# A change to a kernel

A Trainium2 kernel in raw Bass. Each change is traced through the code before it is run; then its result is given, and at the end why.

## The inputs

From the reference program:

~~~python
D_MODEL = 1024
BATCH = 1
SEQ = 256
DEPTH = 2
N_HEADS = 8
HEAD_DIM = 64
V_HEAD_DIM = 2 * HEAD_DIM
ATTN_QK_W = N_HEADS * 2 * HEAD_DIM
ATTN_V_W = N_HEADS * V_HEAD_DIM
Q_BLOCK = 128
CONV_W = 1024
CONV_K = 3
NUM_BUCKETS = 32
MAX_DISTANCE = 128
FF_DENSE = 2816
N_EXPERTS = 8
TOP_K = 2
FF_EXPERT = 3584
RMS_EPS = 1e-6
IN_W = 2 * ATTN_QK_W + ATTN_V_W + 3 * CONV_W + 2 * D_MODEL
N_DENSE_LAYERS = (DEPTH + 1) // 2
N_MOE_LAYERS = DEPTH // 2
kernel_name = "hybrid_diffattn_shortconv_moe_trunk"
_drawn_inputs = setup_inputs
def setup_inputs(seed: int = 0) -> dict:
    key = jax.random.key(seed)
    ks = jax.random.split(key, 17)
    f32 = jnp.float32
    nrm = lambda k, shape, s: (jax.random.normal(k, shape, f32) * s)
    x = jax.random.normal(ks[0], (BATCH, SEQ, D_MODEL), f32)
    rel_bias = nrm(ks[1], (NUM_BUCKETS, N_HEADS), 0.5)
    mix_norm_g = 1.0 + nrm(ks[2], (DEPTH, D_MODEL), 0.02)
    w_in = nrm(ks[3], (DEPTH, D_MODEL, IN_W), D_MODEL ** -0.5)
    lam_qk = nrm(ks[4], (DEPTH, 4, HEAD_DIM), 0.1)
    subln_g = 1.0 + nrm(ks[5], (DEPTH, V_HEAD_DIM), 0.02)
    conv_w = nrm(ks[6], (DEPTH, CONV_K, CONV_W), CONV_K ** -0.5)
    w_o_attn = nrm(ks[7], (DEPTH, ATTN_V_W, D_MODEL), ATTN_V_W ** -0.5)
    w_o_conv = nrm(ks[8], (DEPTH, CONV_W, D_MODEL), CONV_W ** -0.5)
    w_o = nrm(ks[9], (DEPTH, D_MODEL, D_MODEL), D_MODEL ** -0.5)
    ffn_norm_g = 1.0 + nrm(ks[10], (DEPTH, D_MODEL), 0.02)
    dense_w_gate_up = nrm(ks[11], (N_DENSE_LAYERS, D_MODEL, 2 * FF_DENSE), D_MODEL ** -0.5)
    dense_w_down = nrm(ks[12], (N_DENSE_LAYERS, FF_DENSE, D_MODEL), FF_DENSE ** -0.5)
    router_w = nrm(ks[13], (N_MOE_LAYERS, D_MODEL, N_EXPERTS), D_MODEL ** -0.5)
    expert_w_gate_up = nrm(ks[14], (N_MOE_LAYERS, N_EXPERTS, D_MODEL, 2 * FF_EXPERT), D_MODEL ** -0.5)
    expert_w_down = nrm(ks[15], (N_MOE_LAYERS, N_EXPERTS, FF_EXPERT, D_MODEL), FF_EXPERT ** -0.5)
    final_norm_g = 1.0 + nrm(ks[16], (D_MODEL,), 0.02)
    return {"x": x, "rel_bias": rel_bias, "mix_norm_g": mix_norm_g, "w_in": w_in,
            "lam_qk": lam_qk, "subln_g": subln_g, "conv_w": conv_w,
            "w_o_attn": w_o_attn, "w_o_conv": w_o_conv, "w_o": w_o,
            "ffn_norm_g": ffn_norm_g, "dense_w_gate_up": dense_w_gate_up,
            "dense_w_down": dense_w_down, "router_w": router_w,
            "expert_w_gate_up": expert_w_gate_up, "expert_w_down": expert_w_down,
            "final_norm_g": final_norm_g}
def setup_inputs(seed=0):
    import zlib
    import numpy as np
    out = dict(_drawn_inputs(seed))
    spreads = {}
    factors = {}
    for name, (base, spread) in spreads.items():
        noise = np.random.default_rng([zlib.crc32(name.encode()), seed]).standard_normal(out[name].shape)
        drawn = base * np.exp(spread * noise) if base else spread * noise
        out[name] = __import__('jax').numpy.asarray(drawn.astype(out[name].dtype))
    for name, factor in factors.items():
        out[name] = (out[name] * factor).astype(out[name].dtype)
    return out
~~~

## The kernel

This version passes the check below. Parts that the changes do not touch are left out, as marked.

~~~python
import math
from contextlib import ExitStack
import concourse.bass as bass
from concourse import mybir
P = 128
F32 = mybir.dt.float32
F32R = mybir.dt.float32r
I32 = mybir.dt.int32
ALU = mybir.AluOpType
ACT = mybir.ActivationFunctionType
AX = mybir.AxisListType.X
D = 1024
SEQ = 256
TT = SEQ // P
KC = D // P
HEADS = 8
# ... lines 17 to 19 left out
DEPTH = 2
FF = 2816
FE = 3584
EXPERTS = 8
# ... lines 24 to 27 left out
FFW = 256
FSTEPS = FF // FFW
MSTEPS = FE // CHUNK
SLOTS = 3
COLS = EXPERTS + SLOTS + 1
LINE = 384
BIG = 1e30
MIX_HALVES = 44
DENSE_HALVES = 3 * FSTEPS
# ... lines 37 to 40 left out
MOE0 = 2 * MIX_HALVES + DENSE_HALVES
# ... lines 42 to 82 left out
def build(nc, x, rel_bias, mix_norm_g, w_in, lam_qk, subln_g, conv_w, w_o_attn, w_o_conv, w_o,
# ... lines 84 to 86 left out
    with ExitStack() as ctx:
        def sb(name, shape, dt=F32):
            return ctx.enter_context(nc.sbuf_tensor(name, shape, dt))
        def sem(name):
            return ctx.enter_context(nc.semaphore(name))
# ... lines 92 to 94 left out
        X = sb("X", [P, TT, D])
# ... lines 96 to 102 left out
        cT_hi = sb("cT_hi", [P, KC * SEQ], F32R)
# ... lines 104 to 113 left out
        bias = sb("bias", [P, HEADS, LINE])
# ... lines 115 to 122 stand in the diff
        gsub = sb("gsub", [P, DEPTH, P])
# ... lines 124 to 127 left out
        nmax = sb("nmax", [P, 4])
# ... lines 129 to 147 stand in the diff
            return buf[:, :].rearrange("p (k t) -> p k t", t=SEQ)
# ... lines 149 to 154 left out
        hrow, merged = tok_d(q_buf), tok_d(q_buf)
        qT, kT = k_tok(q_buf), k_tok(k_buf)
        v_rows, sig_attn, sig_conv = tok_d(v_buf), tok_d(k_buf), tok_d(v_buf)
        gain = yT[:, :]
# ... lines 159 to 162 left out
        pick_r = cT_hi[:, 1536:1792].rearrange("p (t j) -> p t j", t=TT)
        spread_r = cT_hi[:, 1792:2048].rearrange("p (t j) -> p t j", t=TT)
        pick = prob[:, 0, 0:256].rearrange("p (t j) -> p t j", t=TT)
        xg_hi, xg_lo = hT_hi[:, 0:D], hT_lo[:, 0:D]
        hr_hi, hr_lo = tok_d(aT_hi), tok_d(aT_lo)
        x_in, relb_in, bucket_in, lam_in, sub_in, conv_in, rtr_in, gain_in = (
            sem(n) for n in ("x_in", "relb_in", "bucket_in", "lam_in", "sub_in", "conv_in", "rtr_in", "gain_in"))
# ... lines 170 to 173 left out
        const_ready = sem("const_ready")
# ... lines 175 to 178 left out
        pool_step = sem("pool_step")
        x_new = sem("x_new")
        ss_ready, hrow_ready, norm_ps = sem("ss_ready"), sem("hrow_ready"), sem("norm_ps")
        hT_hi_ready, hT_lo_ready = sem("hT_hi_ready"), sem("hT_lo_ready")
# ... lines 183 to 189 left out
        sig_ready, mT_hi_ready, mT_lo_ready = sem("sig_ready"), sem("mT_hi_ready"), sem("mT_lo_ready")
        d_silu, d_rows, d_turn, d_hi, d_lo = sem("d_silu"), sem("d_rows"), sem("d_turn"), sem("d_hi"), sem("d_lo")
        rtr_hi_ready, rtr_lo_ready, hr_hi_ready, hr_lo_ready = (
# ... lines 193 to 202 stand in the diff
            if n >= RAW:
# ... lines 204 to 206 left out
        def split_hi(act, n, cyc=0):
            act.wait_ge(landed[n % RAW], 16 * (n // RAW + 1) + 16 * cyc)
            if n >= SPLIT:
                act.wait_ge(half_used, n - SPLIT + 1 + RAW * cyc)
            act.activation(w_hi[:, n % SPLIT, :], w_raw[:, n % RAW, :], ACT.Copy).then_inc(hi_ready, 1)
        def split_lo(dve, n, cyc=0):
            dve.wait_ge(hi_ready, n + 1 + RAW * cyc)
            dve.tensor_tensor(w_lo[:, n % SPLIT, :], w_raw[:, n % RAW, :], w_hi[:, n % SPLIT, :],
                              ALU.subtract).then_inc(lo_ready, 1)
# ... lines 216 to 277 left out
        block = ctx.enter_context(nc.Block())
# ... lines 279 to 345 left out
        def _(pool):
            pool.memset(ident[:, :], 0.0).then_inc(pool_step, 1)
            pool.memset(ones[:, :], 1.0).then_inc(pool_step, 1)
            pool.memset(uT[:, :, :], 0.0).then_inc(pool_step, 1)
            pool.wait_ge(pool_step, 3)
            pool.affine_select(out=ident[:, :], in_=ident[:, :], compare_op=ALU.not_equal, fill=1.0, base=0,
# ... lines 352 to 361 stand in the diff
                act.wait_ge(line_ps, h + 1)
                act.activation(bias[:, h, :], bank[4 + h % 4][:, 0:LINE], ACT.Copy).then_inc(line_sb, 1)
# ... lines 364 to 381 left out
            def next_gain(q, source):
                act.wait_ge(hrow_ready, 2 * q)
                act.wait_ge(cT_lo_ready, q + 1)
                act.dma_start(gain, source.partition_broadcast(P)).then_inc(gain_in, 16)
# ... lines 386 to 393 stand in the diff
                        next_gain(3, ffn_norm_g[1])
                        act.dma_start(rtr[:, :].rearrange("p (k e) -> p k e", e=EXPERTS),
                                      router_w[0].rearrange("(k p) e -> p k e", p=P)).then_inc(rtr_in, 16)
# ... lines 397 to 469 left out
            def dense():
# ... lines 471 to 482 left out
                with act.Fori(0, (FSTEPS - 1) // 2) as it:
                    for i in range(2):
# ... lines 485 to 489 left out
                        split_hi(act, n + 4, it)
                        act.wait_ge(half_used, n + 2 + RAW * it)
                        silu(m)
# ... lines 493 to 515 stand in the diff
                def silu(b, m):
                    act.wait_ge(e_rows, MSTEPS * b + m + 1)
                    act.activation(part[:, 0:CHUNK], bank[0][:, :], ACT.Silu).then_inc(e_silu, 1)
# ... lines 519 to 532 stand in the diff
                    act.wait_ge(spread_ps, b + 1)
                    act.activation(spread_r, bank[7][:, 0:SEQ].rearrange("p (t j) -> p t j", t=TT),
                                   ACT.Copy).then_inc(spread_ready, 1)
                    act.activation(gate[:, :], bank[7][:, SEQ:SEQ + 1], ACT.Copy).then_inc(spread_ready, 1)
                    with act.Fori(1, MSTEPS) as m:
# ... lines 538 to 542 left out
                        act.wait_ge(half_used, MOE0 + 8 + RAW * cm)
                        silu(b, m)
# ... lines 545 to 551 stand in the diff
            norm_hi(0)
# ... lines 553 to 561 left out
            norm_sums(3)
# ... lines 563 to 570 stand in the diff
                act.activation(part[:, :], X[:, t, :], ACT.Square, accum_out=ssq[:, t:t + 1]).then_inc(ss_ready, 1)
                act.wait_ge(ss_ready, 8 + t + 1)
        @block.vector
        def _(dve):
            count = [0]
            def chain(ins):
                count[0] += 1
                ins.then_inc(dve_step, 1)
                dve.wait_ge(dve_step, count[0])
# ... lines 580 to 599 stand in the diff
                    for g in range(2):
# ... lines 601 to 604 left out
            def mixer(layer):
                n0 = MIX0[layer]
                for s in range(MIX_HALVES + 1):
# ... lines 608 to 610 left out
                    for kind, i in jobs:
                        if kind == "scores":
                            for m in range(2):
# ... lines 614 to 616 left out
                                chain(dve.tensor_tensor(prob[:, m, :], bank[4 + m][:, 0:LINE], bias[:, i, :],
                                                        ALU.add))
# ... lines 619 to 626 stand in the diff
                        banks = [bank[2 * (u % 2) + t] for t in range(TT)]
# ... lines 628 to 658 left out
                    for kind, i in jobs:
# ... lines 660 to 667 left out
                        if kind == "scores":
# ... lines 669 to 680 left out
                            for t, c0, c1 in ((0, 0, P), (1, P, LINE)):
                                dve.scalar_tensor_tensor(out=wgt[:, c0:c1], in0=prob[:, 1, c0:c1],
                                                         scalar=recip[:, 2 * t + 1:2 * t + 2], in1=wgt[:, c0:c1],
                                                         op0=ALU.mult, op1=ALU.add).then_inc(wgt_ready, 1)
# ... lines 685 to 697 stand in the diff
                            dve.tensor_tensor(k_tok(aT_lo)[:, i, :], bank[6][:, 0:SEQ], k_tok(aT_hi)[:, i, :],
                                              ALU.subtract).then_inc(aT_lo_ready, 1)
                        if kind == "turn_u":
                            dve.wait_ge(uT_ready, 2 * (2 * layer + i) + 2)
                            for tap in (2, 1, 0):
                                for c in range(4):
                                    w = convT[:, layer, tap, 4 * i + c:4 * i + c + 1]
                                    src = uT[:, c, tap:tap + SEQ]
                                    if tap == 2:
                                        ins = dve.tensor_scalar(yTv[:, c, :], src, w, None, ALU.mult)
                                    else:
                                        ins = dve.scalar_tensor_tensor(out=yTv[:, c, :], in0=src, scalar=w,
# ... lines 710 to 730 left out
            def dense():
# ... lines 732 to 757 left out
                for t in range(TT):
                    for hf in range(2):
# ... lines 760 to 844 stand in the diff
                        dve.tensor_copy(dst, bank[b][:, :]).then_inc(xg_dve, 1)
                def take_y(b):
                    for hf in range(2):
                        dve.wait_ge(y_hi_ready, 2 * b + hf + 1)
                        dve.scalar_tensor_tensor(out=y_lo[:, CHUNK * hf:CHUNK * (hf + 1)], in0=bank[4 + hf][:, :],
                                                 scalar=gate[:, 0:1], in1=y_hi[:, CHUNK * hf:CHUNK * (hf + 1)],
                                                 op0=ALU.mult, op1=ALU.subtract).then_inc(y_lo_ready, 1)
# ... lines 852 to 858 stand in the diff
                    dve.wait_ge(e_silu, MSTEPS * b + m + 1)
                    dve.wait_ge(e_lo, MSTEPS * b + m + 1)
                    dve.tensor_tensor(rows[:, 0:CHUNK], bank[1][:, :], part[:, 0:CHUNK], ALU.mult).then_inc(e_rows, 1)
# ... lines 862 to 885 stand in the diff
                        cm = c + m - 1
                        split_lo(dve, MOE0 + 6, cm)
                        turn_lo(b, m - 1)
                        for i in range(7, 11):
                            split_lo(dve, MOE0 + i, cm)
                        gated(b, m)
# ... lines 892 to 897 stand in the diff
            chain(dve.memset(relb[NBUCKETS:64, :], -BIG))
# ... lines 899 to 936 left out
        def _(pe):
# ... lines 938 to 1033 left out
            def dense():
# ... lines 1035 to 1069 left out
                with pe.Fori(0, (FSTEPS - 1) // 2) as it:
                    for i in range(2):
                        m = 2 * it + 1 + i
                        gate_up(n0 + 2 + 3 * i, it)
                        down(n0 + 4 + 3 * i, it, m - 1)
# ... lines 1075 to 1084 stand in the diff
                                      lo[:, k, P * t:P * t + P], rtr_hi[:, e], rtr_lo[:, e], k == 0, k == KC - 1)
# ... lines 1086 to 1101 stand in the diff
                        for c in range(4):
                            for t in range(TT):
                                k = k0 + c
                                ins = pe.matmul(bank[b][:, P * c:P * c + P], src[:, t, P * k:P * k + P], pick_r[:, t, :],
                                                start=t == 0, stop=t == TT - 1)
                        ins.then_inc(gather_ps, 1)
# ... lines 1108 to 1121 left out
                def down(n, cyc, b, m):
                    pe.wait_ge(e_lo, MSTEPS * b + m + 2)
                    for i in range(2):
                        pe.wait_ge(lo_ready, n + i + 1 + RAW * cyc)
                        for j in range(2):
                            whi, wlo = half_parts(n + i, 2, j)
                            at = slice(P * (2 * i + j), P * (2 * i + j) + P)
                            for hf in range(2):
                                cols = slice(CHUNK * hf, CHUNK * (hf + 1))
                                ins = product(pe, bank[4 + hf][:, :], ffT_hi[:, at], ffT_lo[:, at],
                                              whi[:, cols], wlo[:, cols], False, False)
                        ins.then_inc(half_used, 1)
                def scatter(b, i):
                    t, hf = i // 2, i % 2
                    bk = (6, 7, 3, 6)[i]
                    if i == 3:
                        pe.wait_ge(x_add, 4 * b + 1)
                    cols = slice(CHUNK * hf, CHUNK * (hf + 1))
# ... lines 1140 to 1182 stand in the diff
                    scatter(blocks, i)
            pe.wait_ge(const_ready, 4)
# ... lines 1185 to 1222 left out
~~~

## The check

Each version is built for the chip and then run in the instruction-level simulator with its race detector on. The run must end, and the outputs must be finite and agree with the reference within bounds. A version can fail by a data race, a semaphore race, a deadlock, NaN or inf, wrong values, a read of memory that it has not written, or a refusal by the build. The simulator fills memory that was never written with NaN and refuses most reads of bytes that still belong to an earlier tile.

## Change 1, to the kernel above

~~~diff
--- before.py
+++ after.py
@@ -115,8 +115,7 @@
         ident = sb("ident", [P, P])
         before = sb("before", [P, P])
         ones = sb("ones", [P, P])
-        iota_j = sb("iota_j", [P, P])
-        iota_e = sb("iota_e", [P, EXPERTS])
+        iota_1 = sb("iota_1", [P, P])
         zero_r = sb("zero_r", [P, CHUNK], F32R)
         relb = sb("relb", [64, HEADS])
         relb_bc = sb("relb_bc", [64, P])
@@ -129,19 +128,35 @@
         psum_row = sb("psum_row", [P, 4])
         recip = sb("recip", [P, 4])
         ssq = sb("ssq", [P, 2])
-        nw = [sb(f"nw{i}", [P, 2]) for i in range(3)]
+        nw = [sb(f"nw{i}", [P, 2]) for i in range(2)]
         nwi = sb("nwi", [P, 2], I32)
         rtr = sb("rtr", [P, KC * EXPERTS])
         rtr_hi = sb("rtr_hi", [P, KC * EXPERTS], F32R)
         rtr_lo = sb("rtr_lo", [P, KC * EXPERTS], F32R)
-        rt = sb("rt", [P, 16, TT, EXPERTS])
-        rs = sb("rs", [P, 12, TT])
-        posb = sb("posb", [P, TT, COLS])
-        cwb = sb("cwb", [P, TT, COLS])
+        beats = sb("beats", [P, TT, EXPERTS, EXPERTS])
+        ties = sb("ties", [P, TT, EXPERTS, EXPERTS])
+        earlier = sb("earlier", [P, EXPERTS, EXPERTS])
+        rank = sb("rank", [P, TT, EXPERTS])
+        chosen = sb("chosen", [P, 2, TT, EXPERTS])
+        picked = sb("picked", [P, 2, TT, EXPERTS])
+        mask = sb("mask", [P, TT, EXPERTS])
+        first = sb("first", [P, TT, EXPERTS])
+        beyond = sb("beyond", [P, TT, EXPERTS])
+        top = sb("top", [P, 2, TT])
+        gap = sb("gap", [P, TT])
+        places = sb("places", [P, 3, EXPERTS])
+        over = sb("over", [P, EXPERTS])
+        count_a = sb("count_a", [P, EXPERTS])
+        count_b = sb("count_b", [P, EXPERTS])
+        slot_no = sb("slot_no", [P, SLOTS, EXPERTS])
+        slot_of = sb("slot_of", [P, SLOTS, EXPERTS])
+        src = sb("src", [P, 5, EXPERTS])
+        terms = sb("terms", [P, 5, SLOTS, EXPERTS])
+        found = sb("found", [P, 5, SLOTS])
+        seats = sb("seats", [P, 2 * TT, COLS])
+        seat = sb("seat", [P, 2 * TT])
         ctl = sb("ctl", [P, 4])
         ctl_i = sb("ctl_i", [P, 4], I32)
-        pcol = sb("pcol", [P, TT])
-        gcol = sb("gcol", [P, TT])
         gate = sb("gate", [P, 1])
         bank = [ctx.enter_context(nc.psum_tensor(f"bank{b}", [P, CHUNK], F32)) for b in range(8)]
         def k_tok(buf):
@@ -193,10 +208,13 @@
             sem("rtr_hi_ready"), sem("rtr_lo_ready"), sem("hr_hi_ready"), sem("hr_lo_ready"))
         logits_ps, gap_ready, gap_exp, mask_ready, place_ps = (
             sem("logits_ps"), sem("gap_ready"), sem("gap_exp"), sem("mask_ready"), sem("place_ps"))
+        rank_ready, places_out, first_ready, seats_ready, gates_ready = (
+            sem("rank_ready"), sem("places_out"), sem("first_ready"), sem("seats_ready"), sem("gates_ready"))
         route_ready, moe_init = sem("route_ready"), sem("moe_init")
         e_silu, e_rows, e_turn, e_hi, e_lo = sem("e_silu"), sem("e_rows"), sem("e_turn"), sem("e_hi"), sem("e_lo")
         y_hi_ready, y_lo_ready, scatter_ps, x_add = sem("y_hi_ready"), sem("y_lo_ready"), sem("scatter_ps"), sem("x_add")
-        pick_ready, spread_ps, spread_ready = sem("pick_ready"), sem("spread_ps"), sem("spread_ready")
+        pick_r_ready, pick_ready = sem("pick_r_ready"), sem("pick_ready")
+        spread_ps, spread_ready = sem("spread_ps"), sem("spread_ready")
         gather_ps, xg_act, xg_dve = sem("gather_ps"), sem("xg_act"), sem("xg_dve")
         col_ready, moe_step = sem("col_ready"), sem("moe_step")
         def load_half(sp, n, src, cyc=0):
@@ -352,10 +370,54 @@
                                pattern=[[-1, P]], channel_multiplier=1).then_inc(const_ready, 1)
             pool.affine_select(out=before[:, :], in_=ones[:, :], compare_op=ALU.is_gt, fill=0.0, base=0,
                                pattern=[[1, P]], channel_multiplier=-1).then_inc(const_ready, 1)
-            pool.iota(iota_j[:, :], pattern=[[1, P]], base=0, channel_multiplier=0,
+            pool.iota(iota_1[:, :], pattern=[[1, P]], base=1, channel_multiplier=0,
                       allow_small_or_imprecise_dtypes=True).then_inc(const_ready, 1)
-            pool.iota(iota_e[:, :], pattern=[[1, EXPERTS]], base=0, channel_multiplier=0,
-                      allow_small_or_imprecise_dtypes=True).then_inc(const_ready, 1)
+            pool.affine_select(out=earlier[:, :, :], in_=ones[:, 0:EXPERTS * EXPERTS].rearrange("p (e j) -> p e j", e=EXPERTS),
+                               compare_op=ALU.is_gt, fill=0.0, base=0,
+                               pattern=[[1, EXPERTS], [-1, EXPERTS]], channel_multiplier=0).then_inc(const_ready, 1)
+            count = [3]
+            def chain(ins):
+                count[0] += 1
+                ins.then_inc(pool_step, 1)
+                pool.wait_ge(pool_step, count[0])
+            for i in range(SLOTS):
+                chain(pool.memset(slot_no[:, i, :], float(i)))
+            chain(pool.iota(src[:, 0, :], pattern=[[1, EXPERTS]], base=0, channel_multiplier=0,
+                            allow_small_or_imprecise_dtypes=True))
+            chain(pool.memset(seats[:, :, EXPERTS:COLS], 0.0))
+            chain(pool.memset(ctl[:, :], 0.0))
+            for t in range(TT):
+                pool.wait_ge(hr_hi_ready, t + 1)
+                pool.tensor_tensor(hr_lo[:, t, :], hrow[:, t, :], hr_hi[:, t, :], ALU.subtract).then_inc(hr_lo_ready, 1)
+            pool.wait_ge(places_out, 1)
+            chain(pool.tensor_scalar(over[:, :], places[:, 2, :], float(P), None, ALU.is_gt))
+            a, b = over, count_a
+            for step in (1, 2, 4):
+                chain(pool.tensor_copy(b[:, 0:step], a[:, 0:step]))
+                chain(pool.tensor_tensor(b[:, step:EXPERTS], a[:, step:EXPERTS], a[:, 0:EXPERTS - step], ALU.add))
+                a, b = b, (count_b if b is count_a else count_a)
+            chain(pool.tensor_scalar(ctl[:, 0:1], a[:, EXPERTS - 1:EXPERTS], float(EXPERTS), None, ALU.add))
+            chain(pool.tensor_tensor(b[:, :], a[:, :], over[:, :], ALU.subtract))
+            chain(pool.tensor_tensor(slot_of[:, :, :], slot_no[:, :, :],
+                                     b[:, :].unsqueeze(1).to_broadcast([P, SLOTS, EXPERTS]), ALU.subtract))
+            chain(pool.tensor_scalar(slot_of[:, :, :], slot_of[:, :, :], 0.0, None, ALU.is_equal))
+            chain(pool.tensor_tensor(slot_of[:, :, :], slot_of[:, :, :],
+                                     over[:, :].unsqueeze(1).to_broadcast([P, SLOTS, EXPERTS]), ALU.mult))
+            pool.wait_ge(first_ready, 1)
+            chain(pool.tensor_tensor(beyond[:, :, :], mask[:, :, :], first[:, :, :], ALU.subtract))
+            chain(pool.tensor_scalar(src[:, 1:3, :], places[:, 0:2, :], float(P - 1), None, ALU.subtract))
+            chain(pool.tensor_tensor(src[:, 1:3, :], src[:, 1:3, :], beyond[:, :, :], ALU.mult))
+            pool.wait_ge(gates_ready, 1)
+            chain(pool.tensor_copy(src[:, 3:5, :], seats[:, TT:2 * TT, 0:EXPERTS]))
+            for i in range(SLOTS):
+                chain(pool.tensor_tensor(terms[:, :, i, :], src[:, :, :],
+                                         slot_of[:, i:i + 1, :].to_broadcast([P, 5, EXPERTS]), ALU.mult))
+            for n in (4, 2):
+                chain(pool.tensor_tensor(terms[:, :, :, 0:n], terms[:, :, :, 0:n], terms[:, :, :, n:2 * n], ALU.add))
+            chain(pool.tensor_tensor(found[:, :, :], terms[:, :, :, 0], terms[:, :, :, 1], ALU.add))
+            chain(pool.tensor_copy(seats[:, :, EXPERTS:EXPERTS + SLOTS], found[:, 1:5, :]))
+            chain(pool.tensor_copy(ctl[:, 1:1 + SLOTS], found[:, 0, :]))
+            pool.tensor_copy(ctl_i[:, :], ctl[:, :]).then_inc(route_ready, 1)
         @block.scalar
         def _(act):
             for h in range(HEADS):
@@ -386,8 +448,11 @@
             def mixer(layer):
                 n0 = MIX0[layer]
                 for s in range(MIX_HALVES + 1):
-                    if s < MIX_HALVES and (layer == 0 or s + 2 < MIX_HALVES):
+                    if s < MIX_HALVES:
                         split_hi(act, n0 + s + 2)
+                    if s == 38 and layer == 1:
+                        act.wait_ge(rtr_in, 16)
+                        act.activation(rtr_hi[:, :], rtr[:, :], ACT.Copy).then_inc(rtr_hi_ready, 1)
                     if s == 30 and layer == 0:
                         next_gain(1, ffn_norm_g[0])
                     if s == 30 and layer == 1:
@@ -493,23 +558,22 @@
                 turn_hi(FSTEPS - 1)
                 split_hi(act, n0 + DENSE_HALVES + 1)
             def experts():
-                act.wait_ge(rtr_in, 16)
-                act.activation(rtr_hi[:, :], rtr[:, :], ACT.Copy).then_inc(rtr_hi_ready, 1)
                 act.wait_ge(hrow_ready, 8)
                 for t in range(TT):
                     act.activation(hr_hi[:, t, :], hrow[:, t, :], ACT.Copy).then_inc(hr_hi_ready, 1)
+                split_hi(act, MOE0 + 2)
                 act.wait_ge(gap_ready, 1)
-                act.activation(rs[:, 4, :], rs[:, 3, :], ACT.Exp).then_inc(gap_exp, 1)
-                act.wait_ge(route_ready, 1)
-                blocks = act.value_load(ctl_i[0:1, 0:1], min_val=EXPERTS, max_val=EXPERTS + SLOTS)
+                act.activation(gap[:, :], gap[:, :], ACT.Exp).then_inc(gap_exp, 1)
+                act.wait_ge(seats_ready, 1)
+                act.activation(places[:, :, :].rearrange("p a e -> p (a e)"), bank[5][:, 0:3 * EXPERTS],
+                               ACT.Copy).then_inc(places_out, 1)
                 def gathered(g):
                     for i, b, dst in ((0, 6, xg_hi[:, 0:CHUNK]), (2, 3, xg_lo[:, 0:CHUNK])):
                         act.wait_ge(gather_ps, 4 * g + i + 1)
                         act.activation(dst, bank[b][:, :], ACT.Copy).then_inc(xg_act, 1)
                 def take_y(b):
                     act.wait_ge(half_used, MOE0 + BLOCK_HALVES * b)
-                    act.wait_ge(scatter_ps, 4 * b + 1)
-                    act.wait_ge(spread_ready, 2 * b + 1)
+                    act.wait_ge(spread_ready, 2 * b)
                     for hf in range(2):
                         act.activation(y_hi[:, CHUNK * hf:CHUNK * (hf + 1)], bank[4 + hf][:, :], ACT.Copy,
                                        scale=gate[:, 0:1]).then_inc(y_hi_ready, 1)
@@ -519,14 +583,14 @@
                 def turn_hi(b, m):
                     act.wait_ge(e_turn, MSTEPS * b + m + 1)
                     act.activation(ffT_hi, bank[2][:, :], ACT.Copy).then_inc(e_hi, 1)
-                act.wait_ge(moe_init, 1)
-                gathered(0)
-                with act.Fori(0, blocks) as b:
+                def block(b, opening=False):
                     c = CYCLES * b
-                    split_hi(act, MOE0, c)
-                    split_hi(act, MOE0 + 1, c)
-                    take_y(b)
-                    for i in range(2, 6):
+                    if not opening:
+                        split_hi(act, MOE0, c)
+                        split_hi(act, MOE0 + 1, c)
+                        take_y(b)
+                        split_hi(act, MOE0 + 2, c)
+                    for i in range(3, 6):
                         split_hi(act, MOE0 + i, c)
                     act.wait_ge(half_used, MOE0 + 4 + BLOCK_HALVES * b)
                     silu(b, 0)
@@ -545,7 +609,18 @@
                         split_hi(act, MOE0 + 11, cm)
                     turn_hi(b, MSTEPS - 1)
                     gathered(b + 1)
+                act.wait_ge(moe_init, 1)
+                gathered(0)
+                block(0, opening=True)
+                with act.Fori(1, EXPERTS) as b:
+                    block(b)
+                act.wait_ge(route_ready, 1)
+                blocks = act.value_load(ctl_i[0:1, 0:1], min_val=EXPERTS, max_val=EXPERTS + SLOTS)
+                with act.If(blocks > EXPERTS):
+                    with act.Fori(EXPERTS, blocks) as b:
+                        block(b)
                 take_y(blocks)
+                return blocks
             norm_sums(0)
             split_hi(act, 0)
             split_hi(act, 1)
@@ -563,8 +638,7 @@
             norm_hi(3)
             act.wait_ge(hrow_ready, 8)
             act.dma_start(gain, final_norm_g.partition_broadcast(P)).then_inc(gain_in, 16)
-            experts()
-            blocks = act.value_load(ctl_i[0:1, 0:1], min_val=EXPERTS, max_val=EXPERTS + SLOTS)
+            blocks = experts()
             act.wait_ge(x_add, 4 * blocks + 4)
             act.wait_ge(e_rows, MSTEPS * EXPERTS)
             for t in range(TT):
@@ -580,20 +654,19 @@
             def rsqrt_of(sums, scale, n):
                 v, t, y = nw[0][:, 0:n], nw[1][:, 0:n], nwi[:, 0:n].bitcast(F32)
                 chain(dve.tensor_scalar(v, sums, scale, EPS, ALU.mult, ALU.add))
-                chain(dve.tensor_scalar(nwi[:, 0:n], v.bitcast(I32), 1, None, ALU.logical_shift_right))
-                chain(dve.tensor_scalar(nwi[:, 0:n], nwi[:, 0:n], -1.0, float(0x5F3759DF), ALU.mult, ALU.add))
+                chain(dve.tensor_scalar(nwi[:, 0:n], v.bitcast(I32), -0.5, float(0x5F3759DF), ALU.mult, ALU.add))
                 chain(dve.tensor_scalar(v, v, -0.5, None, ALU.mult))
                 for _ in range(3):
                     chain(dve.tensor_tensor(t, y, y, ALU.mult))
                     chain(dve.tensor_tensor(t, t, v, ALU.mult))
                     chain(dve.scalar_tensor_tensor(out=y, in0=t, scalar=1.5, in1=y, op0=ALU.add, op1=ALU.mult))
-                chain(dve.tensor_copy(nw[2][:, 0:n], y))
+                return y
             def norm_rows(q):
                 dve.wait_ge(ss_ready, 2 * q + 2)
-                rsqrt_of(ssq[:, 0:TT], 1.0 / D, TT)
+                y = rsqrt_of(ssq[:, 0:TT], 1.0 / D, TT)
                 dve.wait_ge(gain_in, 16 * (q + 1))
                 for t in range(TT):
-                    dve.scalar_tensor_tensor(out=hrow[:, t, :], in0=X[:, t, :], scalar=nw[2][:, t:t + 1], in1=gain,
+                    dve.scalar_tensor_tensor(out=hrow[:, t, :], in0=X[:, t, :], scalar=y[:, t:t + 1], in1=gain,
                                              op0=ALU.mult, op1=ALU.mult).then_inc(hrow_ready, 1)
             def norm_lo(q):
                 for t in range(TT):
@@ -619,8 +692,12 @@
                             chain(dve.tensor_reduce(nmax[:, 0:2], prob[:, :, 0:P], AX, ALU.max, negate=True))
                             dve.tensor_reduce(nmax[:, 2:4], prob[:, :, P:LINE], AX, ALU.max,
                                               negate=True).then_inc(biased, 1)
-                    if s < MIX_HALVES and (layer == 0 or s + 2 < MIX_HALVES):
+                    if s < MIX_HALVES:
                         split_lo(dve, n0 + s + 2)
+                    if s == 38 and layer == 1:
+                        dve.wait_ge(rtr_hi_ready, 1)
+                        dve.tensor_tensor(rtr_lo[:, :], rtr[:, :], rtr_hi[:, :],
+                                          ALU.subtract).then_inc(rtr_lo_ready, 1)
                     for u in range(UNITS):
                         if last_half(u) != s - 1:
                             continue
@@ -685,13 +762,13 @@
                             dve.wait_ge(wgt_ready, 2 * head + 2)
                         if kind == "values":
                             dve.wait_ge(o_ss, 2 * head + 2)
-                            rsqrt_of(ssq[:, 0:TT], 1.0 / P, TT)
+                            y = rsqrt_of(ssq[:, 0:TT], 1.0 / P, TT)
                             if head:
                                 pl, ph = (layer, i - 1) if i else (layer - 1, HEADS - 1)
                                 job_in_bank(dve, pl, ("turn_a", ph), 6)
                             for t in range(TT):
                                 dve.scalar_tensor_tensor(out=arow[:, t, :], in0=bank[7][:, P * t:P * t + P],
-                                                         scalar=nw[2][:, t:t + 1], in1=gsub[:, layer, :],
+                                                         scalar=y[:, t:t + 1], in1=gsub[:, layer, :],
                                                          op0=ALU.mult, op1=ALU.mult).then_inc(arow_ready, 1)
                         if kind == "turn_a":
                             dve.wait_ge(aT_hi_ready, head + 1)
@@ -760,85 +837,67 @@
                         dve.tensor_tensor(X[:, t, CHUNK * hf:CHUNK * (hf + 1)], X[:, t, CHUNK * hf:CHUNK * (hf + 1)],
                                           bank[4 + 2 * t + hf][:, :], ALU.add).then_inc(x_new, 1)
             def route():
-                def col(i, t):
-                    return rs[:, i, t:t + 1]
-                def first_max(src, i_max, i_eq, i_one):
-                    chain(dve.tensor_reduce(rs[:, i_max, :], src, AX, ALU.max))
+                logits = bank[4][:, 0:TT * EXPERTS].rearrange("p (t e) -> p t e", t=TT)
+                square = [P, TT, EXPERTS, EXPERTS]
+                dve.wait_ge(const_ready, 4)
+                dve.wait_ge(logits_ps, 1)
+                chain(dve.tensor_copy(rank[:, :, :], logits))
+                row, col = rank[:, :, :].unsqueeze(2).to_broadcast(square), rank[:, :, :].unsqueeze(3).to_broadcast(square)
+                dve.tensor_tensor(beats[:, :, :, :], row, col, ALU.is_gt).then_inc(rank_ready, 1)
+                dve.tensor_tensor(ties[:, :, :, :], row, col, ALU.is_equal).then_inc(rank_ready, 1)
+                dve.wait_ge(rank_ready, 2)
+                chain(dve.tensor_tensor(ties[:, :, :, :], ties[:, :, :, :],
+                                        earlier[:, :, :].unsqueeze(1).to_broadcast(square), ALU.mult))
+                chain(dve.tensor_tensor(beats[:, :, :, :], beats[:, :, :, :], ties[:, :, :, :], ALU.add))
+                chain(dve.tensor_reduce(rank[:, :, :], beats[:, :, :, :], AX, ALU.add))
+                dve.tensor_scalar(mask[:, :, :], rank[:, :, :], 2.0, None, ALU.is_lt).then_inc(mask_ready, 1)
+                for r in range(2):
+                    ins = dve.tensor_scalar(chosen[:, r, :, :], rank[:, :, :], float(r), None, ALU.is_equal)
+                    ins.then_inc(rank_ready, 1)
+                dve.wait_ge(rank_ready, 4)
+                both = [P, 2, TT, EXPERTS]
+                for r in range(2):
+                    ins = dve.tensor_tensor(picked[:, r, :, :], chosen[:, r, :, :], logits, ALU.mult)
+                    ins.then_inc(rank_ready, 1)
+                dve.wait_ge(rank_ready, 6)
+                chain(dve.tensor_reduce(top[:, :, :], picked[:, :, :, :], AX, ALU.add))
+                dve.tensor_tensor(gap[:, :], top[:, 1, :], top[:, 0, :], ALU.subtract).then_inc(gap_ready, 1)
+                dve.wait_ge(place_ps, 1)
+                place = bank[5][:, 0:TT * EXPERTS].rearrange("p (t e) -> p t e", t=TT)
+                dve.wait_ge(mask_ready, 1)
+                dve.scalar_tensor_tensor(out=first[:, :, :], in0=place, scalar=float(P), in1=mask[:, :, :],
+                                         op0=ALU.is_lt, op1=ALU.mult).then_inc(first_ready, 1)
+                dve.wait_ge(first_ready, 1)
+                dve.scalar_tensor_tensor(out=seats[:, 0:TT, 0:EXPERTS], in0=place, scalar=1.0, in1=first[:, :, :],
+                                         op0=ALU.add, op1=ALU.mult).then_inc(seats_ready, 1)
+                dve.wait_ge(seats_ready, 1)
+                for t in range(TT):
+                    dve.tensor_scalar(pick_r[:, t, :], iota_1[:, :], seats[:, t, 0:1], None,
+                                      ALU.is_equal).then_inc(pick_r_ready, 1)
+                dve.wait_ge(gap_exp, 1)
+                chain(dve.tensor_scalar(top[:, 1, :], gap[:, :], 1.0, None, ALU.add))
+                chain(dve.reciprocal(top[:, 0, :], top[:, 1, :]))
+                chain(dve.tensor_tensor(top[:, 1, :], gap[:, :], top[:, 0, :], ALU.mult))
+                chain(dve.tensor_tensor(picked[:, :, :, :], chosen[:, :, :, :],
+                                        top[:, :, :].unsqueeze(3).to_broadcast(both), ALU.mult))
+                dve.tensor_tensor(seats[:, TT:2 * TT, 0:EXPERTS], picked[:, 0, :, :], picked[:, 1, :, :],
+                                  ALU.add).then_inc(gates_ready, 1)
+                dve.wait_ge(gates_ready, 1)
+            def experts():
+                for sm, n in ((e_rows, 1), (e_lo, 1), (y_hi_ready, 2), (scatter_ps, 4), (x_add, 4)):
+                    dve.sem_inc(sm, n)
+                dve.sem_inc(moe_init, 1)
+                split_lo(dve, MOE0 + 2)
+                route()
+                def make_pick(g, rest_only=False):
+                    dve.tensor_copy(seat[:, :], seats[:, :, bass.ds(g, 1)].rearrange("p c o -> p (c o)")).then_inc(col_ready, 1)
+                    dve.wait_ge(col_ready, g + 1)
                     for t in range(TT):
-                        chain(dve.tensor_scalar(rt[:, i_eq, t, :], src[:, t, :], col(i_max, t), None, ALU.is_equal))
-                        chain(dve.tensor_tensor(rt[:, i_eq, t, :], rt[:, i_eq, t, :], rt[:, 15, 0, :], ALU.mult))
-                    chain(dve.tensor_reduce(rs[:, 10, :], rt[:, i_eq, :, :], AX, ALU.min))
-                    for t in range(TT):
-                        chain(dve.tensor_scalar(rt[:, i_one, t, :], rt[:, 15, 0, :], col(10, t), None, ALU.is_equal))
-                dve.wait_ge(const_ready, 4)
-                chain(dve.tensor_scalar(rt[:, 15, 0, :], iota_e[:, :], 99.0, None, ALU.subtract))
-                dve.wait_ge(logits_ps, 1)
-                chain(dve.tensor_copy(rt[:, 0, :, :], bank[4][:, 0:TT * EXPERTS].rearrange("p (t e) -> p t e", t=TT)))
-                first_max(rt[:, 0, :, :], 0, 1, 2)
-                chain(dve.scalar_tensor_tensor(out=rt[:, 3, :, :], in0=rt[:, 2, :, :], scalar=-BIG, in1=rt[:, 0, :, :],
-                                               op0=ALU.mult, op1=ALU.add))
-                first_max(rt[:, 3, :, :], 1, 4, 5)
-                dve.tensor_tensor(rs[:, 3, :], rs[:, 1, :], rs[:, 0, :], ALU.subtract).then_inc(gap_ready, 1)
-                dve.tensor_tensor(rt[:, 6, :, :], rt[:, 2, :, :], rt[:, 5, :, :], ALU.add).then_inc(mask_ready, 1)
-                dve.wait_ge(gap_exp, 1)
-                chain(dve.tensor_scalar(rs[:, 5, :], rs[:, 4, :], 1.0, None, ALU.add))
-                chain(dve.reciprocal(rs[:, 6, :], rs[:, 5, :]))
-                chain(dve.tensor_tensor(rs[:, 7, :], rs[:, 4, :], rs[:, 6, :], ALU.mult))
-                for t in range(TT):
-                    chain(dve.tensor_scalar(rt[:, 7, t, :], rt[:, 2, t, :], col(6, t), None, ALU.mult))
-                    chain(dve.scalar_tensor_tensor(out=rt[:, 7, t, :], in0=rt[:, 5, t, :], scalar=col(7, t),
-                                                   in1=rt[:, 7, t, :], op0=ALU.mult, op1=ALU.add))
-                dve.wait_ge(place_ps, 1)
-                chain(dve.tensor_copy(rt[:, 8, :, :], bank[5][:, 0:16].rearrange("p (t e) -> p t e", t=TT)))
-                chain(dve.tensor_copy(rt[:, 9, 0, :], bank[5][:, 16:24]))
-                chain(dve.memset(posb[:, :, :], -1.0))
-                chain(dve.memset(cwb[:, :, :], 0.0))
-                chain(dve.scalar_tensor_tensor(out=rt[:, 10, :, :], in0=rt[:, 8, :, :], scalar=float(P), in1=rt[:, 6, :, :],
-                                               op0=ALU.is_lt, op1=ALU.mult))
-                chain(dve.scalar_tensor_tensor(out=rt[:, 11, :, :], in0=rt[:, 8, :, :], scalar=1.0, in1=rt[:, 10, :, :],
-                                               op0=ALU.add, op1=ALU.mult))
-                chain(dve.tensor_scalar(posb[:, :, 0:EXPERTS], rt[:, 11, :, :], 1.0, None, ALU.subtract))
-                chain(dve.tensor_copy(cwb[:, :, 0:EXPERTS], rt[:, 7, :, :]))
-                chain(dve.tensor_tensor(rt[:, 12, :, :], rt[:, 6, :, :], rt[:, 10, :, :], ALU.subtract))
-                chain(dve.scalar_tensor_tensor(out=rt[:, 12, :, :], in0=rt[:, 8, :, :], scalar=float(P - 1),
-                                               in1=rt[:, 12, :, :], op0=ALU.subtract, op1=ALU.mult))
-                chain(dve.tensor_scalar(rt[:, 9, 1, :], rt[:, 9, 0, :], float(P), None, ALU.is_gt))
-                chain(dve.memset(rt[:, 13, 0, :], 0.0))
-                for e in range(1, EXPERTS):
-                    chain(dve.tensor_tensor(rt[:, 13, 0, e:e + 1], rt[:, 13, 0, e - 1:e], rt[:, 9, 1, e - 1:e], ALU.add))
-                chain(dve.tensor_reduce(ctl[:, 0:1], rt[:, 9, 1, :], AX, ALU.add))
-                chain(dve.tensor_scalar(ctl[:, 0:1], ctl[:, 0:1], float(EXPERTS), None, ALU.add))
-                for s in range(SLOTS):
-                    chain(dve.scalar_tensor_tensor(out=rt[:, 13, 1, :], in0=rt[:, 13, 0, :], scalar=float(s),
-                                                   in1=rt[:, 9, 1, :], op0=ALU.is_equal, op1=ALU.mult))
-                    chain(dve.tensor_tensor(rt[:, 14, 0, :], rt[:, 13, 1, :], iota_e[:, :], ALU.mult))
-                    chain(dve.tensor_reduce(ctl[:, 1 + s:2 + s], rt[:, 14, 0, :], AX, ALU.add))
-                    for t in range(TT):
-                        chain(dve.tensor_tensor(rt[:, 14, 0, :], rt[:, 13, 1, :], rt[:, 12, t, :], ALU.mult))
-                        chain(dve.tensor_tensor(rt[:, 14, 1, :], rt[:, 13, 1, :], rt[:, 7, t, :], ALU.mult))
-                        c = EXPERTS + s
-                        chain(dve.tensor_reduce(posb[:, t, c:c + 1], rt[:, 14, 0, :], AX, ALU.add))
-                        chain(dve.tensor_reduce(cwb[:, t, c:c + 1], rt[:, 14, 1, :], AX, ALU.add))
-                        chain(dve.tensor_scalar(posb[:, t, c:c + 1], posb[:, t, c:c + 1], 1.0, None, ALU.subtract))
-                dve.tensor_copy(ctl_i[:, :], ctl[:, :]).then_inc(route_ready, 1)
-            def experts():
-                dve.wait_ge(rtr_hi_ready, 1)
-                dve.tensor_tensor(rtr_lo[:, :], rtr[:, :], rtr_hi[:, :], ALU.subtract).then_inc(rtr_lo_ready, 1)
-                for t in range(TT):
-                    dve.wait_ge(hr_hi_ready, t + 1)
-                    dve.tensor_tensor(hr_lo[:, t, :], hrow[:, t, :], hr_hi[:, t, :], ALU.subtract).then_inc(hr_lo_ready, 1)
-                route()
-                dve.wait_ge(route_ready, 1)
-                blocks = dve.value_load(ctl_i[0:1, 0:1], min_val=EXPERTS, max_val=EXPERTS + SLOTS)
-                def make_pick(g):
-                    dve.tensor_copy(pcol[:, :], posb[:, :, bass.ds(g, 1)].rearrange("p t o -> p (t o)")).then_inc(col_ready, 1)
-                    dve.tensor_copy(gcol[:, :], cwb[:, :, bass.ds(g, 1)].rearrange("p t o -> p (t o)")).then_inc(col_ready, 1)
-                    dve.wait_ge(col_ready, 2 * g + 2)
-                    for t in range(TT):
-                        dve.tensor_scalar(pick[:, t, :], iota_j[:, :], pcol[:, t:t + 1], None,
+                        dve.tensor_scalar(pick[:, t, :], iota_1[:, :], seat[:, t:t + 1], None,
                                           ALU.is_equal).then_inc(pick_ready, 1)
-                        dve.tensor_scalar(pick_r[:, t, :], iota_j[:, :], pcol[:, t:t + 1], None,
-                                          ALU.is_equal).then_inc(pick_ready, 1)
+                        if not rest_only:
+                            dve.tensor_scalar(pick_r[:, t, :], iota_1[:, :], seat[:, t:t + 1], None,
+                                              ALU.is_equal).then_inc(pick_r_ready, 1)
                 def gathered(g):
                     for i, b, dst in ((1, 7, xg_hi[:, CHUNK:D]), (3, 6, xg_lo[:, CHUNK:D])):
                         dve.wait_ge(gather_ps, 4 * g + i + 1)
@@ -852,7 +911,7 @@
                 def add_scattered(b):
                     for i, bk in enumerate((6, 7, 3, 6)):
                         t, hf = i // 2, i % 2
-                        dve.wait_ge(scatter_ps, 4 * b + i + 2)
+                        dve.wait_ge(scatter_ps, 4 * b + i + 1)
                         dve.tensor_tensor(X[:, t, CHUNK * hf:CHUNK * (hf + 1)], X[:, t, CHUNK * hf:CHUNK * (hf + 1)],
                                           bank[bk][:, :], ALU.add).then_inc(x_add, 1)
                 def gated(b, m):
@@ -862,24 +921,19 @@
                 def turn_lo(b, m):
                     dve.wait_ge(e_hi, MSTEPS * b + m + 1)
                     dve.tensor_tensor(ffT_lo, bank[2][:, :], ffT_hi, ALU.subtract).then_inc(e_lo, 1)
-                chain(dve.memset(gate[:, :], 0.0))
-                chain(dve.memset(cT_hi[:, 1792:2048].bitcast(F32), 0.0))
-                for hf in range(2):
-                    chain(dve.memset(bank[4 + hf][:, :], 0.0))
-                for s in (scatter_ps, spread_ready, e_rows, e_lo):
-                    dve.sem_inc(s, 1)
-                dve.sem_inc(moe_init, 1)
-                make_pick(0)
-                gathered(0)
-                with dve.Fori(0, blocks) as b:
+                def block(b, opening=False):
                     c = CYCLES * b
-                    split_lo(dve, MOE0, c)
-                    split_lo(dve, MOE0 + 1, c)
-                    take_y(b)
-                    for i in range(2, 6):
+                    if not opening:
+                        split_lo(dve, MOE0, c)
+                        split_lo(dve, MOE0 + 1, c)
+                        take_y(b)
+                        split_lo(dve, MOE0 + 2, c)
+                    for i in range(3, 6):
                         split_lo(dve, MOE0 + i, c)
                     gated(b, 0)
-                    add_scattered(b)
+                    if not opening:
+                        add_scattered(b)
+                    dve.wait_ge(route_ready, 1)
                     dve.wait_ge(spread_ps, b + 1)
                     make_pick(b + 1)
                     with dve.Fori(1, MSTEPS) as m:
@@ -892,6 +946,15 @@
                         split_lo(dve, MOE0 + 11, cm)
                     turn_lo(b, MSTEPS - 1)
                     gathered(b + 1)
+                make_pick(0, rest_only=True)
+                gathered(0)
+                block(0, opening=True)
+                with dve.Fori(1, EXPERTS) as b:
+                    block(b)
+                blocks = dve.value_load(ctl_i[0:1, 0:1], min_val=EXPERTS, max_val=EXPERTS + SLOTS)
+                with dve.If(blocks > EXPERTS):
+                    with dve.Fori(EXPERTS, blocks) as b:
+                        block(b)
                 take_y(blocks)
                 add_scattered(blocks)
             chain(dve.memset(zero_r[:, :].bitcast(F32), 0.0))
@@ -1075,10 +1138,10 @@
                         turn(m)
                 down(n0 + DENSE_HALVES - 1, 0, FSTEPS - 1)
             def experts():
-                pe.wait_ge(hT_lo_ready, 16)
                 pe.wait_ge(rtr_lo_ready, 1)
                 hi, lo = k_tok(hT_hi), k_tok(hT_lo)
                 for t in range(TT):
+                    pe.wait_ge(hT_lo_ready, 12 + 2 * (t + 1))
                     for k in range(KC):
                         e = slice(EXPERTS * k, EXPERTS * (k + 1))
                         ins = product(pe, bank[4][:, EXPERTS * t:EXPERTS * (t + 1)], hi[:, k, P * t:P * t + P],
@@ -1086,16 +1149,13 @@
                 ins.then_inc(logits_ps, 1)
                 pe.wait_ge(mask_ready, 1)
                 pe.wait_ge(const_ready, 4)
-                mask = rt[:, 6, :, :]
                 for dst, terms in ((slice(0, 8), ((before, 0),)), (slice(8, 16), ((ones, 0), (before, 1))),
                                    (slice(16, 24), ((ones, 0), (ones, 1)))):
                     for i, (left, t) in enumerate(terms):
                         ins = pe.matmul(bank[5][:, dst], left[:, :], mask[:, t, :], start=i == 0, stop=i == len(terms) - 1)
                 ins.then_inc(place_ps, 1)
-                pe.wait_ge(route_ready, 1)
-                blocks = pe.value_load(ctl_i[0:1, 0:1], min_val=EXPERTS, max_val=EXPERTS + SLOTS)
                 def gather(g):
-                    pe.wait_ge(pick_ready, 4 * g + 4)
+                    pe.wait_ge(pick_r_ready, 2 * g + 2)
                     for i, (src, k0, b) in enumerate(((hr_hi, 0, 6), (hr_hi, 4, 7), (hr_lo, 0, 3), (hr_lo, 4, 6))):
                         if i == 3:
                             pe.wait_ge(xg_act, 2 * g + 1)
@@ -1140,43 +1200,59 @@
                     pe.matmul(bank[bk][:, :], spread_r[:, t, :], y_hi[:, cols], start=True, stop=False)
                     pe.matmul(bank[bk][:, :], spread_r[:, t, :], y_lo[:, cols], start=False,
                               stop=True).then_inc(scatter_ps, 1)
-                def spread(b):
-                    pe.wait_ge(x_add, 4 * b + 2)
+                def spread(b, opening):
+                    if not opening:
+                        pe.wait_ge(x_add, 4 * b + 2)
+                    pe.wait_ge(pick_ready, 2 * b + 2)
                     for t in range(TT):
                         pe.transpose(bank[7][:, P * t:P * t + P], pick[:, t, :], ident[:, :])
                     for t in range(TT):
-                        ins = pe.matmul(bank[7][:, SEQ:SEQ + 1], pick[:, t, :], gcol[:, t:t + 1],
+                        ins = pe.matmul(bank[7][:, SEQ:SEQ + 1], pick[:, t, :], seat[:, TT + t:TT + t + 1],
                                         start=t == 0, stop=t == TT - 1)
                     ins.then_inc(spread_ps, 1)
                 pe.wait_ge(hr_lo_ready, 2)
                 pe.wait_ge(moe_init, 1)
-                gather(0)
-                with pe.Fori(0, blocks) as b:
+                def block(b, opening=False):
                     c = CYCLES * b
                     pe.wait_ge(xg_act, 2 * b + 2)
                     pe.wait_ge(xg_dve, 2 * b + 2)
                     up(MOE0, c, 0)
                     up(MOE0 + 2, c, 1)
-                    pe.wait_ge(y_lo_ready, 2 * b + 2)
+                    if opening:
+                        pe.wait_ge(places_out, 1)
+                    else:
+                        pe.wait_ge(y_lo_ready, 2 * b)
                     for hf in range(2):
                         pe.matmul(bank[4 + hf][:, :], zero_r[:, 0:P], zero_r[:, :], start=True, stop=False,
                                   skip_group_check=True)
-                    for i in range(3):
-                        scatter(b, i)
+                    if not opening:
+                        for i in range(3):
+                            scatter(b, i)
                     turn(b, 0)
-                    scatter(b, 3)
-                    spread(b)
+                    if not opening:
+                        scatter(b, 3)
+                    spread(b, opening)
                     with pe.Fori(1, MSTEPS) as m:
                         cm = c + m - 1
                         up(MOE0 + 4, cm, 0)
                         up(MOE0 + 6, cm, 1)
                         down(MOE0 + 8, cm, b, m - 1)
                         turn(b, m)
-                    pe.wait_ge(spread_ready, 2 * b + 3)
-                    pe.wait_ge(x_add, 4 * b + 4)
+                    pe.wait_ge(spread_ready, 2 * b + 2)
+                    if not opening:
+                        pe.wait_ge(x_add, 4 * b + 4)
                     gather(b + 1)
                     down(MOE0 + BLOCK_HALVES - 2, c, b, MSTEPS - 1)
-                pe.wait_ge(y_lo_ready, 2 * blocks + 2)
+                gather(0)
+                block(0, opening=True)
+                with pe.Fori(1, EXPERTS) as b:
+                    block(b)
+                pe.wait_ge(route_ready, 1)
+                blocks = pe.value_load(ctl_i[0:1, 0:1], min_val=EXPERTS, max_val=EXPERTS + SLOTS)
+                with pe.If(blocks > EXPERTS):
+                    with pe.Fori(EXPERTS, blocks) as b:
+                        block(b)
+                pe.wait_ge(y_lo_ready, 2 * blocks)
                 pe.wait_ge(xg_act, 2 * blocks + 2)
                 pe.wait_ge(xg_dve, 2 * blocks + 2)
                 for i in range(4):
~~~

### Trace

1. Hunks in order.
- SBUF: `iota_1` replaces `iota_j`/`iota_e`; `nw` drops to two; `rt`, `rs`, `posb`, `cwb`, `pcol`, `gcol` give way to `beats`, `ties`, `earlier`, `rank`, `mask`, `first`, `places`, `seats`, `seat` and other small tensors.
- Semaphores added: `rank_ready`, `places_out`, `first_ready`, `seats_ready`, `gates_ready`, `pick_r_ready`.
- Pool: builds `earlier`, writes `hr_lo`, the overflow columns of `seats`, `ctl_i`; raises `route_ready`.
- Act mixer: `split_hi` on every s; `rtr_hi` moves to s == 38.
- Act experts: early `split_hi(MOE0 + 2)`, copy of bank 5 into `places`, block 0 peeled, `take_y` waits changed.
- DVE: `rsqrt_of` fused, returns `y`; mixer `split_lo`, `rtr_lo`; new `route`; new pre-increments; the memsets of `gate`, `cT_hi[:, 1792:2048]` and banks 4, 5 go.
- PE: per-tile `hT_lo_ready` wait, `gather` on `pick_r_ready`, `spread` on `pick_ready`, block 0 peeled.

2. Semaphore bases. Pre-increments: `e_rows` 1, `e_lo` 1, `y_hi_ready` 2, `scatter_ps` 4, `x_add` 4; `spread_ready` and `y_lo_ready` start at 0.
- `take_y(1)`: Act lifts `y_hi_ready` to 3, 4; DVE waits `2 * b + hf + 1` = 3, 4. It lifts `y_lo_ready` to 2; PE block 1 waits `2 * b` = 2.
- `scatter(1, i)` gives 5..8; `add_scattered(1)` waits 5..8 and lifts `x_add` to 5..8; PE waits 5, 6, 8.
- b = 7: scatter 29..32, waits 29..32. With blocks = 8: `y_lo_ready` 16, final `x_add` 36 = `4 * blocks + 4`.
- `spread_ready` is 2 after block 0; `take_y(1)` and PE both wait 2. All counts match.

3. Are the pre-increments ordered with their waiters? Act and PE wait on `moe_init` before the first block, and DVE issues that increment after the others. DVE's own waits follow on the same queue.

4. Weight ring. Act's mixer now splits up to n0 + 45, that is MOE0 and MOE0 + 1; `experts` adds MOE0 + 2; the opening block starts at 3. Does `split_hi(MOE0 + 2)` block the router? It waits `half_used >= MOE0 + 3 - SPLIT`. The passing layer 0 splits n + 2 at step s, with PE having finished at most MOE0 halves here, so SPLIT ≥ 3 suffices. SPLIT, and the sync engine's loading with its `route_ready` use, are left out.

5. Act `take_y` loses `act.wait_ge(scatter_ps, 4 * b + 1)`. Can `y_hi` be overwritten in `take_y(b)` while `scatter(b - 1, ·)` reads it? `take_y` waits `half_used >= MOE0 + BLOCK_HALVES * b`, raised by the last `down` of block b − 1, issued after those scatters. The Trainium skill, "TensorE: Matmul & The Clock Gate", states that matmuls start and end in program order, so the reads are done. `y_lo` is covered through `y_hi_ready`.

6. Banks 4 and 5 before the opening zero matmuls. PE waits `places_out`, so Act's read of bank 5 is done. DVE's reads of bank 4 (`rank` copy, `picked`) end before `rank_ready` 6, and `seats_ready` follows; Act waits `seats_ready` before its copy, which also keeps Act off bank 5 while DVE reads `place`. The place matmuls write bank 5 while DVE reads bank 4, a different bank. `places` reads columns 0:24, all written.

7. `seats`. Pool's memset covers columns 8:12, chained, long before `route_ready`. DVE writes `[0:2, 0:8]` and `[2:4, 0:8]` and waits on both. `make_pick(0)` reads column 0 only. Every later `make_pick` follows `dve.wait_ge(route_ready, 1)`. Largest column: blocks = 11 reads column 11 < COLS = 12, zeros; `iota_1` starts at 1, so nothing is picked. Pool waits `places_out`, `first_ready`, `gates_ready` before reading `places`, `mask`/`first`, and the gates; `first_ready` follows `mask_ready`. No pool operand lies in PSUM. Overflow seat: place − 127 for place ≥ 128 gives 1..128, matching `iota_1`.

8. `make_pick` ordering. `col_ready` is 1 per call, wait g + 1. `pick_r_ready` is 2 from `route`, 4 after `make_pick(1)`; `gather(1)` waits 4. `pick_ready` is 2 after `make_pick(0)`; `spread(0)` waits 2. `seat` is rewritten in `make_pick(b + 1)` after `spread_ps >= b + 1`, so PE's read of `seat[:, 2:4]` is done. Did the earlier `pick_r` writes finish reading `seat`? `gathered(b)` waited on `gather_ps`, raised after PE's wait on `pick_r_ready`. For g = 0 only the `pick` writes read `seat`, and `spread_ps` covers them. `pick_r` is rewritten only after DVE's `gathered(b)` saw the fourth gather.

9. `hr_lo` on pool: `pool.tensor_tensor(hr_lo[:, t, :], ...)` writes `aT_lo`; its declaration is left out. Passing DVE memsets use `.bitcast(F32)` on float32r tensors while `tensor_tensor` writes them directly. On whether GpSimd may write float32r, the Trainium skill does not say. Ordering: `hr_hi_ready` follows `hrow_ready` 8, which follows the mixer's last use of `aT_lo`.

10. `rsqrt_of` returns a view of `nwi`. Reads now come from `nwi` by `scalar_tensor_tensor` ops that carry no `chain`. The next `rsqrt_of` writes `nwi` in its second instruction, after a chained first one. Is that write ordered after the reads? For norms, the next call follows waits on `ss_ready` or `o_ss`, downstream of PE work that waited on `hrow_ready`. For "values", the next head's call waits `o_ss`; `turn_a` of this head waits `aT_hi_ready`, downstream of `arow_ready`, but the job order is left out. The old `nw[2]` copy had this same hazard at a later instruction, and the chained instruction between sits on the same in-order DVE queue. The final norm's DVE lines lie in 899 to 936 and are left out; the diff has no hunk there, so they go through `norm_rows` or would name a missing `nw[2]`.

11. The fused seed: `tensor_scalar(nwi, v.bitcast(I32), -0.5, float(0x5F3759DF), mult, add)`. The Trainium skill, "VectorE: DVE Perf Modes", states that integers are converted to fp32; error near 2^7 in the bit pattern is negligible for a seed. Act's tail reuses `blocks` after `Fori` and `If`, a loaded value not rewritten.

12. DVE `route` internals. `rank` is read by `beats` and `ties`, awaited at `rank_ready` 2 before the reduce rewrites it. `top[:, 1, :]` is rewritten after `gap_exp`, downstream of `gap_ready`. `picked` is rewritten after a chained reduce. `earlier` is 1 where e > j, so ties go to the lower index. Each op has at most one PSUM input. The removed memset of `spread_r` is unneeded since scatter first runs in block 1, after `spread_ready` 2; `gate` likewise.

13. PE's router wait: t = 0 waits 14, t = 1 waits 16; `norm_lo` loops t outermost with two groups, so 14 covers tile 0. Do the logits matmuls into bank 4 collide with a DVE or Act read of tile 1's transposes? Those banks are in left-out lines.

14. Weighing. No printed line shows a certain fault. The riskiest new access is PE's opening zero matmul into banks 4 and 5, closed by `pe.wait_ge(places_out, 1)` through `seats_ready`. Open risks rest on unseen lines: the pool write of `hr_lo`, and the early router matmuls. The forecast is a pass.

Verdict before the run: it passes the check (chance of passing: 57 in 100).

### Result

The version passed the check.

## Why change 1 passed

A near version failed with a data race:

~~~text
PsumBankConflict: PSUM bank conflict (core 0): DVE READ(bank5) and the earlier Activation READ(bank5) both use PSUM bank 5, partitions 0-31, and nothing orders them: the earlier instruction is Activation instruction #404 and engine DVE is only synchronized with Activation instructions through #402.
Prior Instruction I-1530 : ACT Activation wait:S[place_ps]>=1 out=[dt.float32@places_set:[[24, 128], [1, 24]]] in=[dt.float32@bank5_set:[[512, 128], [1, 24]], 0, 1, 0] func=ActivationFunctionType.Copy  update:S[places_out]++1
[cut]
~~~

From that version to this one:

~~~diff
--- before.py
+++ after.py
@@ -209,6 +209,6 @@
         logits_ps, gap_ready, gap_exp, mask_ready, place_ps = (
             sem("logits_ps"), sem("gap_ready"), sem("gap_exp"), sem("mask_ready"), sem("place_ps"))
-        rank_ready, places_out, first_ready, gates_ready = (
-            sem("rank_ready"), sem("places_out"), sem("first_ready"), sem("gates_ready"))
+        rank_ready, places_out, first_ready, seats_ready, gates_ready = (
+            sem("rank_ready"), sem("places_out"), sem("first_ready"), sem("seats_ready"), sem("gates_ready"))
         route_ready, moe_init = sem("route_ready"), sem("moe_init")
         e_silu, e_rows, e_turn, e_hi, e_lo = sem("e_silu"), sem("e_rows"), sem("e_turn"), sem("e_hi"), sem("e_lo")
@@ -565,5 +565,5 @@
                 act.wait_ge(gap_ready, 1)
                 act.activation(gap[:, :], gap[:, :], ACT.Exp).then_inc(gap_exp, 1)
-                act.wait_ge(place_ps, 1)
+                act.wait_ge(seats_ready, 1)
                 act.activation(places[:, :, :].rearrange("p a e -> p (a e)"), bank[5][:, 0:3 * EXPERTS],
                                ACT.Copy).then_inc(places_out, 1)
@@ -869,6 +869,7 @@
                                          op0=ALU.is_lt, op1=ALU.mult).then_inc(first_ready, 1)
                 dve.wait_ge(first_ready, 1)
-                chain(dve.scalar_tensor_tensor(out=seats[:, 0:TT, 0:EXPERTS], in0=place, scalar=1.0, in1=first[:, :, :],
-                                               op0=ALU.add, op1=ALU.mult))
+                dve.scalar_tensor_tensor(out=seats[:, 0:TT, 0:EXPERTS], in0=place, scalar=1.0, in1=first[:, :, :],
+                                         op0=ALU.add, op1=ALU.mult).then_inc(seats_ready, 1)
+                dve.wait_ge(seats_ready, 1)
                 for t in range(TT):
                     dve.tensor_scalar(pick_r[:, t, :], iota_1[:, :], seats[:, t, 0:1], None,
@@ -1219,5 +1220,4 @@
                     up(MOE0 + 2, c, 1)
                     if opening:
-                        pe.wait_ge(first_ready, 1)
                         pe.wait_ge(places_out, 1)
                     else:
~~~

The easiest place to break is bank 5. After `place_ps`, two engines read it: DVE reads `place` twice (the ops that write `first` and `seats[:, 0:TT, 0:EXPERTS]`), and Act copies `bank[5][:, 0:3 * EXPERTS]` into `places`. Before the change DVE alone read these sums, so no order between two readers was needed.

The rule comes from the Trainium skill, "PSUM — Partial Sum Buffer": two engines on one bank and quadrant at once collide, reads against reads included, and readers can get wrong data. The message agrees: it refuses a DVE read and an Activation read of bank 5, partitions 0-31.

In the near version Act's copy, I-1530, carried only `wait:S[place_ps]>=1`, the same count DVE waits for, so both engines were released together. The DVE instruction is not shown; only the two reads of `place` fit, and the message does not tell which.

Here `act.wait_ge(seats_ready, 1)` holds the copy back. `seats_ready` is raised on completion of DVE's second read of `place`, which is issued after `dve.wait_ge(first_ready, 1)`, so both DVE reads are finished. The chain continues: the copy raises `places_out`, and `pe.wait_ge(places_out, 1)` guards the opening zero matmuls into banks 4 and 5. Behaviour on the chip: not run.

The trace in hindsight. Step 6 decided it: the wait on `seats_ready` "keeps Act off bank 5 while DVE reads `place`". Step 14 ranked PE's zero matmul as riskiest, while the near version broke on the Act and DVE reads. Step 2's counts recount correctly: 5..8, 29..32, 16, 36.

Steps 4, 9, 10 and 13 rested on left-out lines: SPLIT and the weight loading, the declaration of `aT_lo`, the job order and final norm, the transpose banks. Step 10 also leaned on queue order and on the old code's hazard. The pass settles, for the build and simulator only, the pool write of `hr_lo`, the early router matmuls and the reuse of `nwi`.

To carry over. When a change gives a PSUM bank and quadrant a second reading engine, check that one engine waits, directly or through another engine's wait, for the other's last read of that bank; both waiting only for the same count of the matmul's semaphore leaves the two reads unordered.
